# A change to a kernel

A Trainium2 kernel in raw Bass. Each change is traced through the code before it is run; then its result is given, and at the end why.

## The inputs

From the reference program:

~~~python
D_MODEL = 1024
BATCH = 1
SEQ = 512
DEPTH = 1
D_MIX = D_MODEL
RWKV_WIDTH = D_MIX // 2
RWKV_HEAD_DIM = 64
RWKV_HEADS = RWKV_WIDTH // RWKV_HEAD_DIM
DECAY_LORA = 64
ICLR_LORA = 64
GATE_LORA = 128
GLA_V_WIDTH = D_MIX - RWKV_WIDTH
GLA_HEADS = 4
GLA_DV = GLA_V_WIDTH // GLA_HEADS
GLA_DK = GLA_DV // 2
GLA_K_WIDTH = GLA_HEADS * GLA_DK
GLA_GATE_LORA = 16
GLA_TAU = 16.0
GLA_CHUNK = 16
N_GROUPS = 4
EXPERTS_PER_GROUP = 8
N_EXPERTS = N_GROUPS * EXPERTS_PER_GROUP
TOP_K = 2
D_EXPERT = 512
MOE_BLOCK = 128
RMS_EPS = 1e-6
RWKV_GN_EPS = 64e-5
RWKV_SPLITS = (RWKV_WIDTH, RWKV_WIDTH, RWKV_WIDTH, DECAY_LORA, DECAY_LORA, ICLR_LORA, ICLR_LORA, GATE_LORA)
GLA_SPLITS = (GLA_K_WIDTH, GLA_K_WIDTH, GLA_V_WIDTH, GLA_GATE_LORA, GLA_GATE_LORA, GLA_V_WIDTH)
RWKV_COLS = sum(RWKV_SPLITS)
D_IN_PROJ = RWKV_COLS + sum(GLA_SPLITS)
DEPTH_2 = 2
GRID_W = 64
CTX_LEN = 256
N_EVEN = (DEPTH_2 + 1) // 2
N_ODD = DEPTH_2 // 2
RNN_WIDTH = D_MODEL // 2
LRU_HEADS = 8
LRU_C = 8.0
def setup_inputs(seed=0):
    out = dict(first_inputs(seed))
    for name, value in second_inputs(seed + 1).items():
        if name != "x":
            out[name + "_2"] = value
    return out
def setup_inputs(seed=0):
    import zlib
    import numpy as np
    out = dict(_drawn_inputs(seed))
    spreads = {}
    factors = {'rw_a0_f': 2.746,
     'rw_a0_b': 2.721,
     'rw_ln_b': 4.363,
     'moe_b_coarse': 6.249,
     'moe_b_fine': 4.809,
     'conv_a_b_2': 3.578,
     'lru_br_2': 64.0,
     'lru_bi_2': 40.948,
     'conv_b_b_2': 8.0,
     'filt_freq_2': 2.812,
     'cf_b1_2': 8.0,
     'cf_dw_b_2': 8.0,
     'cf_ln_g_2': 2.759,
     'cf_ln_b_2': 32.71,
     'cf_b2_2': 24.053,
     'rw_w2_f': 3.108,
     'rw_w2_b': 2.674,
     'norm2_g_2': 2.678}
    for name, (base, spread) in spreads.items():
        noise = np.random.default_rng([zlib.crc32(name.encode()), seed]).standard_normal(out[name].shape)
        drawn = base * np.exp(spread * noise) if base else spread * noise
        out[name] = jnp.asarray(drawn.astype(out[name].dtype))
    for name, factor in factors.items():
        out[name] = (out[name] * factor).astype(out[name].dtype)
    return out
~~~

## The kernel

This version passes the check below. Parts that the changes do not touch are left out, as marked.

~~~python
import math
from contextlib import ExitStack
import numpy as np
import concourse.bass as bass
from concourse import mybir
ALU = mybir.AluOpType
ACT = mybir.ActivationFunctionType
F32 = mybir.dt.float32
F32R = mybir.dt.float32r
I32 = mybir.dt.int32
U32 = mybir.dt.uint32
AX = mybir.AxisListType
# ... lines 13 to 29 left out
RW_CHUNK, RW_LEVELS = 64, 6
# ... lines 31 to 72 left out
    def up(self, by=1):
        self.n += by
        return self.sem, by
class Since:
    def __init__(self, counter, ahead=0):
        self.counter, self.base = counter, counter.n + ahead
    def up(self, by=1):
        return self.counter.up(by)
    def at(self, n):
        return self.counter.sem, self.base + n
# ... lines 83 to 123 left out
def shape_constants():
# ... lines 125 to 138 left out
    tok, to = row % RW_CHUNK, np.arange(RW_CHUNK)[None, :]
# ... lines 140 to 150 left out
    cols.add("reset", np.tile(np.arange(T) % RW_CHUNK != 0, (P, 1)))
# ... lines 152 to 166 left out
def build(nc, A, out, vec_at, const_at):
    ctx = ExitStack()
    with ctx:
# ... lines 170 to 177 left out
        def place(name, at, shape, dt=F32):
# ... lines 179 to 187 left out
        ident, ones, head_ones, before, spread = (table(n, P) for n in ("ident", "ones", "head_ones", "before", "spread"))
# ... lines 189 to 197 left out
        dve_step = signal("dve_step")
# ... lines 199 to 224 left out
        class SplitWeights:
# ... lines 226 to 252 left out
            def split_hi(self, act, i):
                if i >= len(self.units):
                    return
                at = slice(0, self.cols[i])
# ... lines 257 to 260 left out
            def split_lo(self, pool, first, end=None):
                for i in range(first, len(self.units) if end is None else end):
                    at = slice(0, self.cols[i])
                    pool.wait_ge(hi_done.sem, self.h0 + i + 1)
                    nc.gpsimd.tensor_tensor(self.lo[:, i % 2, :, at], self.raw[:, i % 2, :, at], self.hi[:, i % 2, :, at].bitcast(F32), ALU.subtract).then_inc(lo_done.sem, 1)
            def split_lo_unit(self, dve, i):
                if i >= len(self.units):
                    return
                at = slice(0, self.cols[i])
                dve.wait_ge(hi_done.sem, self.h0 + i + 1)
                nc.vector.tensor_tensor(self.lo[:, i % 2, :, at], self.raw[:, i % 2, :, at], self.hi[:, i % 2, :, at].bitcast(F32), ALU.subtract).then_inc(lo_done.sem, 1)
# ... lines 272 to 352 left out
        def project_first(W, rows, masks, masks_in, parts, proj, gla_q, gla_k, gla_v, gla_gl, gla_og, sums, back, reset, jobs):
            w, spans = w_first, first_spans
            def flat(t):
                return t.rearrange("p c n -> p (c n)")
# ... lines 357 to 372 left out
            with ExitStack() as st:
# ... lines 374 to 383 left out
                spare = [flat(proj[:, 2 * t:2 * t + 2, :]) for t in range(KT)]
# ... lines 385 to 393 left out
                with nc.Block() as block:
# ... lines 395 to 409 left out
                    def _(pe):
# ... lines 411 to 418 left out
                        for last in W.product_pair([ps[:, 0, :], ps[:, 1, :]], 0, parts, slice(0, T), lambda k: pe.wait_ge(*x_lo.at(max(k + 1, 2)))):
                            last.then_inc(*mm_done.up())
                        for i, (u, j, kind, idx) in enumerate(tiles):
# ... lines 422 to 438 left out
                            else:
                                if i in starts:
                                    W.ready(pe, u)
                                if kind == "v":
                                    last = W.product(ps[:, i % 8, 0:UNIT_COLS], u, 0, parts, slice(idx * P, (idx + 1) * P), swap=True)
                                else:
                                    last = W.product(ps[:, i % 8, :], u, j, parts, slice(0, T))
                            last.then_inc(*mm_done.up())
                    @block.scalar
                    def _(act):
# ... lines 449 to 459 left out
                        for k in range(KD):
                            act.wait_ge(*turned.at(k + 1))
                            nc.scalar.activation(parts[0][:, k, :], ps[:, k, :], ACT.Copy, scale=vcol("ln1_w", k)).then_inc(*x_hi.up())
# ... lines 463 to 465 left out
                        for d, name in enumerate(("gla_gb_f", "gla_gb_b")):
                            ins = nc.scalar.activation(neg[:, 2 * d:2 * d + 2], vcol(name, 0, 2), ACT.Copy, scale=-1.0)
# ... lines 468 to 471 left out
                        for i, (u, j, kind, idx) in enumerate(tiles):
# ... lines 473 to 478 left out
                            elif kind == "qk":
                                dst = gla_q if idx < 2 else gla_k
                                ins = nc.scalar.activation(dst[:, idx % 2, :], src, ACT.Copy, scale=GLA_DK ** -0.5 if idx < 2 else 1.0)
# ... lines 482 to 486 left out
                            elif kind == "z":
                                at = 2 * j + idx
                                nc.scalar.activation(sums[:, at, :], src, ACT.Relu, bias=neg[:, at:at + 1], scale=-1.0)
# ... lines 490 to 497 left out
                            if i == z_end:
                                act.wait_ge(act_evac.sem, a0 + i + 1)
                                alink(nc.scalar.activation(flat(back), flat(back), ACT.Exp, scale=-1.0))
                                nc.scalar.activation(flat(back), flat(back), ACT.Ln, bias=1.0).then_inc(gates.sem, 1)
# ... lines 502 to 505 left out
                    def _(dve):
# ... lines 507 to 519 left out
                        for k in range(KD):
                            dve.wait_ge(*x_hi.at(k + 1))
                            V.scalar_tensor_tensor(parts[1][:, k, :], ps[:, k, :], vcol("ln1_w", k), parts[0][:, k, :].bitcast(F32), ALU.mult, ALU.subtract).then_inc(*x_lo.up())
# ... lines 523 to 525 left out
                        V.tensor_tensor(gl_parts[1][:], w_gl[:], gl_parts[0][:].bitcast(F32), ALU.subtract).then_inc(*gl_split.up())
                        for i, (u, j, kind, idx) in enumerate(tiles):
                            if kind == "rwkv":
# ... lines 529 to 531 left out
                                vlink(nc.vector.scalar_tensor_tensor(dst, dst, 0.5, p, ALU.mult, ALU.subtract))
# ... lines 533 to 535 left out
                            if i == z_end + 2:
                                dve.wait_ge(gates.sem, 1)
                                vlink(nc.vector.tensor_tensor(flat(back), flat(back), flat(sums), ALU.add))
                            if i in (z_end + 3, z_end + 4):
                                d = i - z_end - 3
                                way = slice(None, None, -1) if d else slice(None)
# ... lines 542 to 544 left out
                            if i == z_end + 5:
                                blocks = [x.rearrange("p c (b i) -> p (c b) i", i=GLA_SUB) for x in (back, sums)]
                                mid = blocks[1][:, :, GLA_SUB // 2:GLA_SUB // 2 + 1]
                                nc.vector.tensor_tensor(blocks[0], blocks[1], mid.to_broadcast([P, 4 * T // GLA_SUB, GLA_SUB]), ALU.subtract)
# ... lines 549 to 572 left out
                        if j % 2:
                            act.wait_ge(mm_done.sem, m0 + j + 1)
                            nc.scalar.activation(dst[:, n, :], ps[:, j % 8, 0:src.shape[1] * P], ACT.Copy).then_inc(*act_evac.up())
                @block.vector
                def _(dve):
                    for j, (src, dst, n) in enumerate(jobs):
                        if j % 2 == 0:
                            dve.wait_ge(mm_done.sem, m0 + j + 1)
                            nc.vector.tensor_copy(dst[:, n, :], ps[:, j % 8, 0:src.shape[1] * P]).then_inc(*dve_evac.up())
        def rwkv_inputs(proj, kk, w2, a2, g2, kd_sum, bufs, spare, reset):
            r_, k_, v_ = proj[:, 0:4, :], proj[:, 4:8, :], proj[:, 8:12, :]
            qt, rt, kt, bt, tot, v_back = (bufs[n] for n in ("q", "r", "k", "b", "tot", "v_back"))
            sq = kt[:, 1]
            decay = math.exp(-0.5)
            w0_at, a0_at = ("rw_w0_f", "rw_w0_b"), ("rw_a0_f", "rw_a0_b")
            def flat(t):
# ... lines 589 to 601 stand in the diff
                        for to, name in ((w2[0:64, :], "rw_w2_f"), (w2[64:128, :], "rw_w2_b"), (a2[0:64, :], "rw_a2_f"), (a2[64:128, :], "rw_a2_b")):
                            sp.dma_start(to, A[name]).then_inc(*here.up(16))
                        sp.dma_start(g2[:], A["rw_g2"]).then_inc(*gate_here.up(16))
                        sp.wait_ge(*here.at(64))
                        sp.wait_ge(*gate_here.at(16))
                    @block.tensor
                    def _(pe):
                        def head_sums(c):
                            pe.wait_ge(*squared.at(c + 1))
                            nc.tensor.matmul(ps[32 * c:32 * c + 32, 0, :], head_ones[:, 0:P:4], sq[:, c, :], start=True, stop=True).then_inc(*summed.up())
                        def low_w(d, c):
                            rows = slice(64 * d, 64 * d + 64)
                            nc.tensor.matmul(ps[:, 4 + c, :], w2[rows, c * P:(c + 1) * P], proj[rows, 12, :], start=True, stop=True).then_inc(*low_done.up())
                        def low_a(d, c, bank):
                            rows = slice(64 * d, 64 * d + 64)
# ... lines 617 to 627 left out
                        for c in range(CT):
                            r = slice(32 * c, 32 * c + 32)
# ... lines 630 to 637 left out
                    def _(act):
                        def sigmoids(d, which):
                            for c in range(CT):
                                n = (2 * d + which) * CT + c
                                bank = c if d and which else 4 + c
                                act.wait_ge(*low_done.at(n + 1))
                                nc.scalar.activation((sgs, as_)[which][d][:, c, :], ps[:, bank, :], ACT.Sigmoid, bias=vcol((w0_at, a0_at)[which][d], c)).then_inc(*sig_done.up())
                        def gains(d):
                            act.wait_ge(*kept.at(1))
                            act.wait_ge(*sig_done.at((2 * d + 2) * CT))
                            for c in range(CT):
                                ins = nc.scalar.activation(kds[d][:, c, :], as_[d][:, c, :], ACT.Identity, bias=keep[:, c:c + 1], scale=vcol("rw_k_a", c))
                            ins.then_inc(*kd_done.up())
                        def decays(d):
                            act.wait_ge(*scanned.at(d + 1))
# ... lines 653 to 663 stand in the diff
                        nc.scalar.activation(proj[:, 12, :], proj[:, 12, :], ACT.Tanh).then_inc(*tanh_done.up())
                        act.wait_ge(*summed.at(CT))
                        nc.scalar.activation(sq[:, 0, :], ps[:, 0, :], ACT.Sqrt).then_inc(*rooted.up())
                        sigmoids(0, 0)
                        sigmoids(0, 1)
                        nc.scalar.activation(proj[:, 14, :], proj[:, 14, :], ACT.Sigmoid)
                        gains(0)
                        sigmoids(1, 0)
                        sigmoids(1, 1)
# ... lines 673 to 679 stand in the diff
                    def _(dve):
                        V = nc.vector
                        def scan(d):
                            for c in range(CT):
                                dve.wait_ge(*sig_done.at(2 * d * CT + c + 1))
# ... lines 685 to 693 stand in the diff
                        def gated(d):
# ... lines 695 to 708 stand in the diff
                        V.tensor_scalar(keep[:], vcol("rw_k_a", 0, CT), -1.0, 1.0, ALU.mult, ALU.add).then_inc(*kept.up())
                        dve.wait_ge(*rooted.at(1))
# ... lines 711 to 717 stand in the diff
                        keys(0)
                        scan(1)
# ... lines 720 to 726 stand in the diff
                        vlink(V.tensor_tensor(flat(kd_sum), flat(kd_sum), flat(kd2), ALU.add))
                        for c in range(CT):
                            V.scalar_tensor_tensor(kd_sum[:, c, :], r_[:, c, :], vcol("rw_r_k", c), kd_sum[:, c, :], ALU.mult, ALU.mult)
        def rwkv_scan(bufs, v_, y, masks, side):
            C, N_STEP, BLK, TOP = RW_CHUNK, T // RW_CHUNK, 2 * CT, RW_LEVELS - 1
            qt, rt, kt, bt, tot, v_back = (bufs[n] for n in ("q", "r", "k", "b", "tot", "v_back"))
            X2, Z2, N2, RB2, RK2, S2, vt2, diag2 = (bufs[n] for n in ("X", "Z", "N", "RB", "RK", "S", "v_tok", "diag"))
            U, BT, rhs, sa, b_tok, k_tok = (bufs[n] for n in ("U", "BT", "rhs", "sa", "b_tok", "k_tok"))
            same, strict, incl = masks["same64"], masks["strict64"], masks["incl64"]
            first, first_t = masks["level0"], masks["level0_t"]
            rows = (slice(0, C), slice(C, 2 * C))
            blocks = [(d, c) for d in range(2) for c in range(CT)]
            def level(l):
                return masks["levels"][:, (l - 1) * (C // 2):l * (C // 2)]
            def part(ap, l, which):
# ... lines 742 to 779 left out
            with ExitStack() as st:
                pe_did, dve_did, act_did, pool_did = (signal("rw_" + n) for n in ("pe", "dve", "act", "pool"))
                later = Modulation(st, side, at=(SCAN_AT["mod_w"], SCAN_AT["mod_silu"]))
                with nc.Block() as block:
# ... lines 784 to 787 left out
                    def _(pe):
# ... lines 789 to 795 left out
                        for i, job in enumerate(jobs):
# ... lines 797 to 800 left out
                            at = slice(j * C, (j + 1) * C)
# ... lines 802 to 877 left out
                    def y_at(j, d):
                        at = slice(j * C, (j + 1) * C)
# ... lines 880 to 894 left out
                                    pool.wait_ge(dve_did.sem, done_at[("S", j - 1, 0, 0)][1])
# ... lines 896 to 913 left out
                    def _(dve):
                        tt, sided = nc.vector.tensor_tensor, 0
                        dve.wait_ge(pool_did.sem, 1)
                        for i, job in enumerate(jobs):
# ... lines 918 to 921 left out
                            X, Z, N, RB, RK = (x[j % 2] for x in (X2, Z2, N2, RB2, RK2))
                            mine = slice(d * CT, (d + 1) * CT)
# ... lines 924 to 956 left out
        def rwkv_output(proj, y, kd_sum, g2, ahead):
            v_ = proj[:, 8:12, :]
            with ExitStack() as st:
# ... lines 960 to 962 left out
                with nc.Block() as block:
# ... lines 964 to 971 left out
                    def _(pe):
# ... lines 973 to 981 left out
                        for c in range(CT):
                            r = slice(32 * c, 32 * c + 32)
# ... lines 984 to 1013 left out
        def gla_mixer(q, k, v, sums, back, og, o, both):
            NT, C, N, HALF = 2, GLA_CHUNK, GLA_N, GLA_SUB
            limit = math.exp(GLA_CLAMP)
            rows = (slice(0, 64), slice(64, 128))
            def flat(t):
                return t.rearrange("p c n -> p (c n)")
# ... lines 1020 to 1023 left out
            with ExitStack() as st:
# ... lines 1025 to 1033 left out
                mean, root, scale = (sbuf(st, "g_" + n, [P, N * NT]) for n in ("mean", "root", "scale"))
                to_end, exped, scaled_k, kt_ps, kt_sb, att_ps, att_sb, u_ps, state, qc_sb = (signal("gla_" + n) for n in ("to_end", "exped", "scaled", "kt_ps", "kt_sb", "att_ps", "att_sb", "u_ps", "state", "qc_sb"))
# ... lines 1036 to 1038 left out
                MULT = {(d, name): 4 * d + j + 1 for d in range(2) for j, name in enumerate(("kc", "own", "q", "cross"))}
# ... lines 1040 to 1047 left out
                with nc.Block() as block:
                    @block.tensor
                    def _(pe):
                        mm = nc.tensor.matmul
                        for d in range(2):
# ... lines 1053 to 1063 left out
                            pe.wait_ge(exped.sem, EXP[(d, "again")])
# ... lines 1065 to 1115 left out
                    def _(act):
                        act_exp = nc.scalar.activation
                        for d in range(2):
                            act_exp(flat(way(ek, d)), flat(way(back, d)), ACT.Exp, scale=1.0 / GLA_TAU).then_inc(exped.sem, 1)
                            act.wait_ge(to_end.sem, 2 * d + 1)
                            act_exp(flat(way(kc, d)), flat(way(kc, d)), ACT.Exp, scale=1.0 / GLA_TAU).then_inc(exped.sem, 1)
                            act_exp(flat(way(eq, d)), flat(way(back, d)), ACT.Exp, scale=-1.0 / GLA_TAU).then_inc(exped.sem, 1)
                            act.wait_ge(to_end.sem, 2 * d + 2)
                            act_exp(flat(way(ex, d)), flat(way(ex, d)), ACT.Exp, scale=1.0 / GLA_TAU).then_inc(exped.sem, 1)
                            act.wait_ge(scaled_k.sem, MULT[(d, "own")])
                            nc.scalar.activation(slots(d)[:, :, 0 if d else 3, :], slots(d)[:, :, 2 if d else 1, :], ACT.Copy).then_inc(exped.sem, 1)
# ... lines 1127 to 1129 left out
                        alink(act_exp(flat(qc), flat(sums), ACT.Exp, scale=-1.0 / GLA_TAU))
# ... lines 1131 to 1133 left out
                        ins.then_inc(exped.sem, 1)
# ... lines 1135 to 1145 left out
                    def _(dve):
                        V = nc.vector
                        for d in range(2):
                            end = chunks(sums, d)[:, :, 0:1] if d else chunks(sums, d)[:, :, C - 1:C]
                            V.tensor_tensor(chunks(kc, d), chunks(sums, d), end.to_broadcast([P, NT * N, C]), ALU.subtract).then_inc(to_end.sem, 1)
# ... lines 1151 to 1153 left out
                            V.tensor_tensor(way(ex, d).rearrange("p c (n i) -> p (c n) i", i=HALF), src, anchor.to_broadcast([P, NT * N, HALF]), ALU.subtract).then_inc(to_end.sem, 1)
                        for d in range(2):
                            dve.wait_ge(exped.sem, EXP[(d, "kc")])
                            V.tensor_tensor(flat(way(kc, d)), flat(way(kc, d)), flat(k), ALU.mult).then_inc(scaled_k.sem, 1)
                            split = [x.rearrange("p c (n b i) -> p (c n) b i", b=2, i=HALF) for x in (way(ek, d), k[:, :, :])]
                            V.scalar_tensor_tensor(slots(d)[:, :, 2 * d:2 * d + 2, :], split[0], limit, split[1], ALU.min, ALU.mult).then_inc(scaled_k.sem, 1)
                            dve.wait_ge(exped.sem, EXP[(d, "eq")])
                            V.scalar_tensor_tensor(flat(way(eq, d)), flat(way(eq, d)), limit, flat(q), ALU.min, ALU.mult).then_inc(scaled_k.sem, 1)
                            dve.wait_ge(exped.sem, EXP[(d, "ex")])
# ... lines 1163 to 1183 left out
                        dve.wait_ge(exped.sem, EXP["z"])
                        chain(0)
                        for d in range(2):
                            ins = V.tensor_tensor(flat(way(qc, d)), flat(way(qc, d)), flat(q), ALU.mult)
# ... lines 1188 to 1190 left out
                        for j in range(5):
                            if j < 4:
                                at = slice(4 * j, 4 * j + 4)
# ... lines 1194 to 1196 left out
                            if j > 0:
                                at = slice(4 * (j - 1), 4 * j)
                                n0 = N - 2 * j
                                dve.wait_ge(rooted.sem, j)
                                vlink(V.reciprocal(scale[:, at], root[:, at]))
                                to = on[:, n0:n0 + 2, :, :].rearrange("p n c i -> p (n c) i")
                                V.tensor_tensor(to, ps[:, j - 1, :].rearrange("p (g i) -> p g i", i=P), scale[:, at].unsqueeze(2).to_broadcast([P, 4, P]), ALU.mult).then_inc(normed.sem, 1)
                        for j, half in enumerate((1, 0)):
                            dve.wait_ge(turned.sem, j + 1)
                            at = slice(half * 4 * C, (half + 1) * 4 * C)
# ... lines 1207 to 1219 left out
        route_src_lo = signal("route_src_lo")
        route_shift_done = signal("route_shift_done")
        route_x_based = signal("route_x_based")
        route_x_done = signal("route_x_done")
        route_xw_done = signal("route_xw_done")
        route_sq_done = signal("route_sq_done")
        route_total_done = signal("route_total_done")
        route_bias_here = signal("route_bias_here")
        route_scored = signal("route_scored")
        route_ms_done = signal("route_ms_done")
        route_root_done = signal("route_root_done")
        route_rstd_done = signal("route_rstd_done")
        route_lg_done = signal("route_lg_done")
# ... lines 1233 to 1237 left out
        class Residual:
            BANKS, LOGITS, SUMS = 6, 6, 7
            ROW_BANKS = (2, 3, 4, 5, 0, 1, SUMS, LOGITS)
            def __init__(self, tag, region, W, src, h_hi, h_lo, norm, n_log, gate=None, bias=None, side=None):
# ... lines 1242 to 1257 left out
                self.src_lo = Since(route_src_lo)
                self.shift_done = Since(route_shift_done)
                self.x_based = Since(route_x_based)
                self.x_done = Since(route_x_done)
                self.xw_done = Since(route_xw_done)
                self.sq_done = Since(route_sq_done)
                self.total_done = Since(route_total_done)
                self.bias_here = Since(route_bias_here)
                self.scored = Since(route_scored)
                self.ms_done = Since(route_ms_done)
                self.root_done = Since(route_root_done)
                self.rstd_done = Since(route_rstd_done)
                self.lg_done = Since(route_lg_done)
# ... lines 1271 to 1334 left out
            def scalar_rows(self, act, first, end):
                if first == 0:
                    act.wait_ge(*self.rstd_done.at(1))
                for j in range(first, end):
# ... lines 1339 to 1343 left out
                    nc.scalar.activation(row, ps[:, self.ROW_BANKS[j], :], ACT.Copy, scale=self.rstd[:, n:n + 1]).then_inc(*self.row_out.up())
                    act.wait_ge(*self.row_out.at(j + 1))
                    nc.scalar.activation(self.dealt(self.h_hi, n, half), row.rearrange("q (p k) -> q p k", k=KD), ACT.Copy).then_inc(*self.row_hi.up())
            def gpsimd(self, pool):
# ... lines 1348 to 1353 left out
                for j, (n, half) in enumerate(self.rows):
                    pool.wait_ge(*self.row_hi.at(j + 1))
                    row = self.row[:, j % 4, :].rearrange("q (p k) -> q p k", k=KD)
                    nc.gpsimd.tensor_tensor(self.dealt(self.h_lo, n, half), row, self.dealt(self.h_hi, n, half).bitcast(F32), ALU.subtract).then_inc(*self.row_lo.up())
# ... lines 1358 to 1361 left out
            def tensor_tiles(self, pe, bias_rows):
# ... lines 1363 to 1366 left out
                for m in range(KD):
# ... lines 1368 to 1372 left out
                    W.product(ps[:, m % self.BANKS, :], m // self.per, (m % self.per) * P, self.parts, slice(0, T), arrived=arrived).then_inc(*mm_done.up())
# ... lines 1374 to 1398 left out
            def vector_tiles(self, dve, route_bias=None):
# ... lines 1400 to 1404 left out
                for k in range(KD):
                    dve.wait_ge(*self.src_hi.at(k + 1))
                    V.tensor_tensor(self.parts[1][:, k, :], self.src[:, k, :], self.parts[0][:, k, :].bitcast(F32), ALU.subtract).then_inc(*self.src_lo.up())
# ... lines 1408 to 1435 left out
        def residual_route_first(R, region, rankm, wts, cnt, load_ahead):
# ... lines 1437 to 1457 left out
            with nc.Block() as block:
# ... lines 1459 to 1478 left out
                def _(act):
                    R.scalar_tiles(act)
                    act.wait_ge(dve_out.sem, v0 + 1)
                    nc.scalar.activation(t4[:], t4[:], ACT.Exp).then_inc(*act_out.up())
                    R.scalar_rows(act, 0, 3)
                    act.wait_ge(dve_out.sem, v0 + 2)
                    nc.scalar.activation(col["e2"][:], col["e2"][:], ACT.Exp).then_inc(*act_out.up())
                    R.scalar_rows(act, 3, 2 * KT)
                @block.vector
                def _(dve):
# ... lines 1489 to 1492 left out
                    V.tensor_tensor(t4[:], coarse, over(col["m"][:], NG), ALU.subtract).then_inc(*dve_out.up())
# ... lines 1494 to 1508 left out
                    V.tensor_tensor(col["e2"][:], col["m2"][:], col["m1"][:], ALU.subtract).then_inc(*dve_out.up())
# ... lines 1510 to 1528 left out
        def count_overflows(region, cnt, over_one, over_first, over_int):
# ... lines 1530 to 1543 left out
            tt(cux[:], cum[:], nov[:], ALU.subtract)
# ... lines 1545 to 1550 left out
            tt(over_first[:], overflows, over_first[:], ALU.subtract)
# ... lines 1552 to 1556 left out
        def residual_route_choice(l, R, region, shift, rankm, wts, load_ahead):
# ... lines 1558 to 1568 left out
            with nc.Block() as block:
# ... lines 1570 to 1593 left out
                def _(act):
                    R.scalar_tiles(act)
                    act.wait_ge(dve_out.sem, v0 + 1)
                    nc.scalar.activation(lg[:], lg[:], ACT.Exp).then_inc(*act_out.up())
                    R.scalar_rows(act, 0, 2 * KT)
                @block.vector
                def _(dve):
# ... lines 1601 to 1606 left out
                    V.tensor_tensor(lg[:], lg[:], col[:].unsqueeze(2).to_broadcast([P, KT, E]), ALU.subtract).then_inc(*dve_out.up())
# ... lines 1608 to 1628 left out
        def experts_pass(tag, ring, h_hi, h_lo, rankm, wts, n_exp, w_gate, w_up, w_down, ff, out_gate, shift=None, extra=None):
# ... lines 1630 to 1712 left out
            def load_quarter(sp, i, group, q):
                s = slot(i, group == 0)
                at = slice(q * 1024, (q + 1) * 1024)
# ... lines 1716 to 1723 left out
            def run(region, aside=None, load_also=None):
# ... lines 1725 to 1779 left out
                with nc.Block() as block:
# ... lines 1781 to 1809 left out
                    def _(pe):
                        def group(g, first_group=False, last_group=False):
# ... lines 1812 to 1863 left out
                            for p in range(PAIRS):
# ... lines 1865 to 1923 left out
                                def down(w, f, at, half):
                                    for x in range(2):
                                        rows = slice(x * SLOTS, (x + 1) * SLOTS)
# ... lines 1927 to 1966 left out
                    def _(act):
# ... lines 1968 to 1970 left out
                        def group(g, last_group):
                            def after_pe(*job):
                                act.wait_ge(mm.sem, g * NM + job_at[job])
                            for p in range(PAIRS):
# ... lines 1975 to 1983 left out
                                for half in range(2):
                                    if last_group and p == PAIRS - 1:
                                        act.wait_ge(*half_done.at(half + 1))
                                    nc.scalar.activation(Y_hi[:, half * 512:(half + 1) * 512], ps[:, DOWN + half, :], ACT.Copy, scale=w_slot[:]).then_inc(act_did.sem, 1)
# ... lines 1988 to 1995 left out
                    def _(dve):
# ... lines 1997 to 2002 left out
                        def group(g, first_group=False, last_group=False):
# ... lines 2004 to 2011 left out
                            for p in range(PAIRS):
# ... lines 2013 to 2030 left out
                                for half in range(2):
                                    after_act("hi", p, half)
                                    at = slice(half * 512, (half + 1) * 512)
                                    nc.vector.scalar_tensor_tensor(Y_lo[:, at], ps[:, DOWN + half, :], w_slot[:], Y_hi[:, at].bitcast(F32), ALU.mult, ALU.subtract).then_inc(dve_did.sem, 1)
# ... lines 2035 to 2048 left out
        def overflow_pass(h_hi, h_lo, rankm, wts, over_one, over_first, over_int, load_also):
# ... lines 2050 to 2052 left out
            with ExitStack() as st:
# ... lines 2054 to 2077 left out
                with nc.Block() as block:
# ... lines 2079 to 2141 left out
                    def _(dve):
                        n = blocks(dve)
                        with dve.If(n > 0):
                            with dve.Fori(0, N_OVER) as o:
                                with dve.If(o < n):
# ... lines 2147 to 2159 left out
                                    done("shift", V.tensor_tensor(r_o[:], r_o[:], over_first[:, bass.ds(o, 1)].to_broadcast([P, KT]), ALU.subtract))
# ... lines 2161 to 2179 left out
        class EvenInputs:
# ... lines 2181 to 2193 left out
            def run(self, gate, xa, hy, gates, rate, state, jobs):
# ... lines 2195 to 2243 left out
                with nc.Block() as block:
# ... lines 2245 to 2248 left out
                    def _(pe):
                        def product(i):
# ... lines 2251 to 2253 left out
                            if kind == "ctx":
                                arrived = (lambda k: pe.wait_ge(ctx_lo.sem, k + 1)) if i == 0 else None
                                last = W.product(bank(i)[:, 0:CTX], u, half * P, hc_parts, slice(0, CTX), arrived=arrived)
                            else:
                                arrived = (lambda k: pe.wait_ge(*x_lo.at(k + 1))) if i == nth[("x", 0, 0, 4)] else None
                                last = W.product(bank(i), u, half * P, parts, slice(0, T), arrived=arrived)
# ... lines 2260 to 2295 left out
                    def _(act):
# ... lines 2297 to 2334 left out
                        for i, (kind, u, half, col) in enumerate(tiles):
                            evacuate(i)
                            if i == 3:
                                alink(nc.scalar.activation(e[:], lam, ACT.Abs))
                                alink(nc.scalar.activation(e[:], e[:], ACT.Exp, scale=-1.0))
# ... lines 2340 to 2344 left out
                            if kind == "gate" and u == 1 and half == CT - 1:
                                act.wait_ge(lru_gated.sem, 1)
                                act.wait_ge(act_evac.sem, a0 + i + 1)
                                for j in range(n_j):
                                    ins = nc.scalar.activation(th[:, j, :], r[:, j, :], ACT.Tanh, scale=rate[:, 1, j:j + 1])
                                ins.then_inc(*act_out.up())
                            if i == last_gelu:
                                act.wait_ge(act_out.sem, act0 + 2)
                                for j in range(n_j):
                                    ins = nc.scalar.activation(r[:, j, :], r[:, j, :], ACT.Exp, scale=rate[:, 0, j:j + 1])
# ... lines 2355 to 2359 left out
                    def _(dve):
# ... lines 2361 to 2391 left out
                        def low(k):
                            dve.wait_ge(*x_hi.at(k + 1))
                            V.scalar_tensor_tensor(parts[1][:, k, :], dst[:, k % 3, :], mods[0][:, k:k + 1], parts[0][:, k, :].bitcast(F32), ALU.add, ALU.subtract).then_inc(*x_lo.up())
# ... lines 2395 to 2402 left out
                        def rates():
                            dve.wait_ge(act_out.sem, act0 + 1)
                            vlink(V.scalar_tensor_tensor(e[:], lam, 0.0, e[:], ALU.min, ALU.subtract))
                            V.tensor_scalar(rate[:, 0, :], e[:], LRU_C, None, ALU.mult)
                            V.tensor_scalar(rate[:, 1, :], e[:], -LRU_C, None, ALU.mult).then_inc(lru_gated.sem, 1)
                        def scan(j):
                            way = slice(None, None, -1) if j >= CT else slice(None)
# ... lines 2410 to 2448 left out
                    def _(pool):
                        for k in range(KD):
                            pool.wait_ge(ctx_hi.sem, k + 1)
                            nc.gpsimd.tensor_tensor(hc_parts[1][:, k, :], hc[:, k % HC, :], hc_parts[0][:, k, :].bitcast(F32), ALU.subtract).then_inc(ctx_lo.sem, 1)
# ... lines 2453 to 2455 left out
                        for d in range(2):
                            mine = slice(d * CT, (d + 1) * CT)
# ... lines 2458 to 2466 left out
        def whole_spectrum(low, mirror, even, odd, q):
            nc.vector.tensor_tensor(low, even, odd, ALU.add)
            if q == 0:
                return nc.vector.tensor_tensor(mirror, even, odd, ALU.subtract)
            return nc.vector.tensor_tensor(mirror, odd, even, ALU.subtract)
        def lru_and_filters(xa, gates, rate, start, total, spec, Kc, Ks, at):
# ... lines 2473 to 2498 left out
            with nc.Block() as block:
# ... lines 2500 to 2538 left out
                def _(act):
# ... lines 2540 to 2558 left out
                    for j in range(n_j):
                        nc.scalar.activation(th[:, j, :], r[:, j, :], ACT.Tanh, scale=rate[:, 1, j:j + 1]).then_inc(*act_out.up())
                    act.wait_ge(act_out.sem, a0 + 3 * n_j)
                    for j in range(n_j):
                        nc.scalar.activation(r[:, j, :], r[:, j, :], ACT.Exp, scale=rate[:, 0, j:j + 1]).then_inc(*act_out.up())
# ... lines 2564 to 2570 left out
                def _(dve):
# ... lines 2572 to 2580 left out
                    def window(o, t):
# ... lines 2582 to 2588 left out
                        V.tensor_tensor(fdiff[o][:, t, :], both[:, t % 2, 0, :], both[:, t % 2, 1, :], ALU.subtract).then_inc(f_window.sem, 1)
# ... lines 2590 to 2598 left out
                    def scan(j):
# ... lines 2600 to 2602 left out
                        way = slice(None, None, -1) if j >= CT else slice(None)
# ... lines 2604 to 2633 left out
        def hyena_conv(o, z, to, gates, spec, inv, inv_here, Kc, Ks, ahead, at):
            with ExitStack() as st:
# ... lines 2636 to 2646 left out
                with nc.Block() as block:
# ... lines 2648 to 2682 left out
                    def _(dve):
# ... lines 2684 to 2690 left out
                        def product(f, cols):
                            at = slice(f, None, HF)
# ... lines 2693 to 2698 left out
                            V.tensor_tensor(y0, y0, p0, ALU.subtract)
                            vlink(V.tensor_tensor(y1, y1, p1, ALU.add))
                        def fold(cols):
                            low, high = slice(0, HF), slice(HF, KT)
                            V.tensor_tensor(B[:, 0, 0, :, cols], Y[:, 0, low, cols], Y[:, 0, high, cols], ALU.add)
                            V.tensor_tensor(B[:, 0, 1, :, cols], Y[:, 1, low, cols], Y[:, 1, high, cols], ALU.subtract)
                            V.tensor_tensor(B[:, 1, 0, :, cols], Y[:, 0, low, cols], Y[:, 0, high, cols], ALU.subtract)
                            V.tensor_tensor(B[:, 1, 1, :, cols], Y[:, 1, low, cols], Y[:, 1, high, cols], ALU.add).then_inc(*dve_out.up())
                        strips = [slice(n * per * P, (n + 1) * per * P) for n in range(CT // per)]
# ... lines 2708 to 2765 left out
        def conformer(W, u, acc, at, shift, ahead, loaded):
# ... lines 2767 to 2781 left out
            with nc.Block() as block:
# ... lines 2783 to 2791 left out
                def _(pe):
# ... lines 2793 to 2806 left out
                    for m in range(KD):
# ... lines 2808 to 2810 left out
                        if m == 0:
                            for last in W.product_pair([bank(0, 0), bank(0, 1)], 0, parts, slice(0, T), lambda k: pe.wait_ge(*in_lo.at(k + 1))):
                                last.then_inc(*mm_done.up())
                        else:
                            for half in range(2):
                                W.product(bank(m, half), m, half * P, parts, slice(0, T)).then_inc(*mm_done.up())
# ... lines 2817 to 2853 left out
                def _(dve):
# ... lines 2855 to 2857 left out
                    def low(k):
                        dve.wait_ge(*in_hi.at(k + 1))
                        V.scalar_tensor_tensor(parts[1][:, k, :], u[:, k, :], shift(k), parts[0][:, k, :].bitcast(F32), ALU.add, ALU.subtract).then_inc(*in_lo.up())
# ... lines 2861 to 2885 left out
                    for c in range(KD):
                        V.tensor_tensor(acc[:, c, :], acc[:, c, :], ps[:, MEAN, :], ALU.subtract).then_inc(centred.sem, 1)
# ... lines 2888 to 2894 left out
        def norm_and_store(gain, gain_here):
            with ExitStack() as st:
# ... lines 2897 to 2904 left out
                with nc.Block() as block:
# ... lines 2906 to 2927 left out
                    def _(dve):
                        V = nc.vector
                        dve.wait_ge(gain_here.sem, 16)
                        for t in range(KT):
                            at = slice(t, t + 1)
# ... lines 2933 to 2937 left out
                            for half in range(2):
                                to = slice(half * 512, (half + 1) * 512)
# ... lines 2940 to 2946 left out
        with ExitStack() as blk1:
            mix = sbuf(blk1, "mix", [P, 2 * CT, T])
            with ExitStack() as mixers:
                first_mask = const_at["base_end"] + 1
                mk = sbuf(mixers, "masks", [P, A["consts"].shape[1] - first_mask])
                sizes = {"both64": 2 * RW_CHUNK, "same64": RW_CHUNK, "strict64": RW_CHUNK, "incl64": RW_CHUNK, "level0": RW_CHUNK, "level0_t": RW_CHUNK,
                         "levels": (RW_LEVELS - 1) * RW_CHUNK // 2, "reset": T}
# ... lines 2954 to 2967 left out
                with ExitStack() as rwkv:
# ... lines 2969 to 2971 left out
                    kk = sbuf(rwkv, "rw_kk", [P, CT, T])
                    kd_sum = sbuf(rwkv, "rw_kd_sum", [P, CT, T])
                    with ExitStack() as scan:
                        bufs = {n: sbuf(scan, "rw_" + n, [P, 2, CT, T]) for n in ("q", "r", "k", "b")}
                        bufs["v_back"] = sbuf(scan, "rw_v_back", [P, CT, T])
                        bufs["tot"] = sbuf(scan, "rw_tot", [P, T // RW_CHUNK, 2 * CT])
                        rwkv_inputs(proj, kk, w2, a2, g2, kd_sum, bufs, mix[:, 0:CT, :], masks["reset"])
                        def again(t, n):
                            return [t.rearrange("p c n -> p (c n)")[:, m * T:(m + 1) * T].rearrange("p (h i) -> p h i", i=RW_CHUNK) for m in range(n)]
                        old = again(proj[:, 0:8, :], 8) + again(kk[:, :, :], 4)
                        for n in ("X", "Z", "N", "RB", "RK", "v_tok"):
                            bufs[n] = [old.pop(), old.pop()]
                        for n in ("S", "diag"):
                            bufs[n] = [sbuf(scan, "rw_" + n, [P, 2 * CT, RW_CHUNK]) for _ in range(2)]
                        bufs["U"] = {l: sbuf(scan, "rw_U", [P, 2 * CT, RW_CHUNK]) for l in range(1, RW_LEVELS)}
                        for n in ("BT", "rhs", "sa", "b_tok", "k_tok"):
                            bufs[n] = sbuf(scan, "rw_" + n, [P, 2 * CT, RW_CHUNK])
# ... lines 2989 to 2991 left out
            with ExitStack() as moe:
# ... lines 2993 to 3009 left out
                N = EvenInputs(NORM_AT)
# ... lines 3011 to 3074 left out
def more_layout(a, ins):
# ... lines 3076 to 3085 left out
    for j, name in enumerate(("lru_wr_2", "lru_wi_2")):
        for h in range(8):
            at = slice(64 * (h % 2), 64 * (h % 2) + 64)
# ... lines 3089 to 3101 left out
~~~

## The check

Each version is built for the chip and then run in the instruction-level simulator with its race detector on. The run must end, and the outputs must be finite and agree with the reference within bounds. A version can fail by a data race, a semaphore race, a deadlock, NaN or inf, wrong values, a read of memory that it has not written, or a refusal by the build. The simulator fills memory that was never written with NaN and refuses most reads of bytes that still belong to an earlier tile.

## Change 1, to the kernel above

~~~diff
--- before.py
+++ after.py
@@ -589,13 +589,13 @@
                 return t[:, :, :].rearrange("p c n -> p (c n)")
             squared, summed, inverted, spreaded, scaled_keys = (Since(x) for x in (route_sq_done, route_scored, route_rstd_done, route_row_done, route_xw_done))
             tanh_done, low_done, sig_done, rooted, kd_done, exped = (Since(x) for x in (route_row_out, mm_done, route_row_hi, route_root_done, route_bias_here, act_out))
-            kept, scanned, subbed, ex_read, decayed = (Since(x) for x in (route_ms_done, route_total_done, route_src_lo, route_x_done, route_lg_done))
+            kept, scanned, ex_read, decayed = (Since(x) for x in (route_ms_done, route_total_done, route_x_done, route_lg_done))
             here, gate_here = Since(inputs_in), Since(route_weights_here)
             with ExitStack() as st:
                 sg, cc, ex, a_, kd2 = (sbuf(st, "rw_" + n, [P, CT, T]) for n in ("sg", "cc", "ex", "a", "kd"))
                 keep = sbuf(st, "rw_keep", [P, CT])
                 sgs, ccs, as_, kds = (sg, spare), (cc, v_back), (a_, qt[:, 1]), (kd_sum, kd2)
-                EX, SG, CC, TOT = 1, 2, 3, 4
+                EX, CC, TOT = 1, 2, 3
                 with nc.Block() as block:
                     @block.sync
                     def _(sp):
@@ -653,11 +653,9 @@
                             if d:
                                 act.wait_ge(*ex_read.at(1))
                             nc.scalar.activation(flat(ex), flat(ccs[d]), ACT.Exp, scale=decay).then_inc(*exped.up())
-                            act.wait_ge(*subbed.at(d + 1))
-                            nc.scalar.activation(flat(sgs[d]), flat(sgs[d]), ACT.Exp, scale=-decay).then_inc(*exped.up())
-                            act.wait_ge(*exped.at(4 * d + EX))
+                            act.wait_ge(*exped.at(3 * d + EX))
                             nc.scalar.activation(flat(ccs[d]), flat(ccs[d]), ACT.Exp, scale=-decay).then_inc(*exped.up())
-                            act.wait_ge(*exped.at(4 * d + CC))
+                            act.wait_ge(*exped.at(3 * d + CC))
                             ends = ccs[d][:, :, 0:T:RW_CHUNK] if d else ccs[d][:, :, RW_CHUNK - 1:T:RW_CHUNK]
                             to = tot[:, :, d * CT:(d + 1) * CT].rearrange("p n c -> p c n")
                             nc.scalar.activation(to[:, :, ::-1] if d else to, ends, ACT.Copy).then_inc(*exped.up())
@@ -673,7 +671,7 @@
                         decays(0)
                         gains(1)
                         decays(1)
-                        act.wait_ge(*exped.at(4 + TOT))
+                        act.wait_ge(*exped.at(3 + TOT))
                         act.wait_ge(*decayed.at(2))
                         nc.scalar.activation(v_back[:, :, ::-1], v_[:, :, :], ACT.Copy)
                     @block.vector
@@ -685,9 +683,8 @@
                                 x, s = (ccs[1][:, c, ::-1], sgs[1][:, c, ::-1]) if d else (cc[:, c, :], sg[:, c, :])
                                 ins = V.tensor_tensor_scan(x, reset, s, 0.0, ALU.mult, ALU.add)
                             ins.then_inc(*scanned.up())
-                        def less_own(d):
-                            dve.wait_ge(*scanned.at(d + 1))
-                            V.tensor_tensor(flat(sgs[d]), flat(ccs[d]), flat(sgs[d]), ALU.subtract).then_inc(*subbed.up())
+                        def chunked(x):
+                            return x.rearrange("p c (n i) -> p c n i", i=RW_CHUNK)
                         def keys(d):
                             dve.wait_ge(*kd_done.at(d + 1))
                             vlink(V.tensor_tensor(flat(kds[d]), flat(kds[d]), flat(k_), ALU.mult))
@@ -695,14 +692,16 @@
                             V.tensor_tensor(flat(as_[d]), flat(as_[d]), flat(kk), ALU.mult)
                         def products(d):
                             q, r, k, b = ((x[:, d, :, ::-1] if d else x[:, d]) for x in (qt, rt, kt, bt))
-                            dve.wait_ge(*exped.at(4 * d + EX))
+                            dve.wait_ge(*exped.at(3 * d + EX))
                             vlink(V.tensor_tensor(k, kds[d][:, :, :], ex[:, :, :], ALU.mult))
                             V.scalar_tensor_tensor(b, as_[d][:, :, :], -1.0, ex[:, :, :], ALU.mult, ALU.mult).then_inc(*ex_read.up())
-                            dve.wait_ge(*exped.at(4 * d + SG))
+                            dve.wait_ge(*exped.at(3 * d + TOT))
+                            V.tensor_tensor(r, r_[:, :, :], ccs[d][:, :, :], ALU.mult)
                             dve.wait_ge(*ex_read.at(d + 1))
-                            V.tensor_tensor(q, kk[:, :, :], sgs[d][:, :, :], ALU.mult)
-                            dve.wait_ge(*exped.at(4 * d + TOT))
-                            V.tensor_tensor(r, r_[:, :, :], ccs[d][:, :, :], ALU.mult).then_inc(*decayed.up())
+                            own, one_earlier, start = (slice(0, -1), slice(1, None), slice(-1, None)) if d else (slice(1, None), slice(0, -1), slice(0, 1))
+                            q, c, x = chunked(q), chunked(ccs[d][:, :, :]), chunked(kk[:, :, :])
+                            V.tensor_tensor(q[:, :, :, own], x[:, :, :, own], c[:, :, :, one_earlier], ALU.mult).then_inc(*decayed.up())
+                            V.tensor_copy(q[:, :, :, start], x[:, :, :, start])
                         for c in range(CT):
                             vlink(V.tensor_scalar(kk[:, c, :], k_[:, c, :], vcol("rw_k_k", c), None, ALU.mult))
                             V.tensor_tensor(sq[:, c, :], kk[:, c, :], kk[:, c, :], ALU.mult).then_inc(*squared.up())
@@ -711,7 +710,6 @@
                         vlink(V.tensor_scalar(sq[:, 0, :], sq[:, 0, :], 1e-12, None, ALU.max))
                         V.reciprocal(sq[:, 1, :], sq[:, 0, :]).then_inc(*inverted.up())
                         scan(0)
-                        less_own(0)
                         for c in range(CT):
                             dve.wait_ge(*spreaded.at(c + 1))
                             V.tensor_tensor(kk[:, c, :], kk[:, c, :], ps[:, c, :], ALU.mult).then_inc(*scaled_keys.up())
@@ -720,7 +718,6 @@
                         dve.wait_ge(*scaled_keys.at(CT))
                         gated(0)
                         products(0)
-                        less_own(1)
                         keys(1)
                         gated(1)
                         products(1)
~~~

### Trace

1. The diff in order.
 - `subbed` (on `route_src_lo`) disappears. Stage numbers become `EX, CC, TOT = 1, 2, 3`.
 - `decays(d)`: the Exp over `sgs[d]` and its wait on `subbed` go. The waits become `3 * d + EX` and `3 * d + CC`.
 - The ScalarE tail waits `exped.at(3 + TOT)` before it writes `v_back`.
 - VectorE: `less_own` goes and `chunked` is new.
 - `products(d)`: `r` moves ahead of `q`. `q` becomes a shifted product over `ccs[d]` plus a `tensor_copy` of chunk starts. `decayed` is now raised by the shifted product.
 - The two calls of `less_own` are removed.

2. Semaphore counts on `exped`. Each `decays(d)` now holds three increments: Exp into `ex`, Exp in place on `ccs[d]`, Copy into `tot`. For d=0 the values are 1, 2, 3; for d=1 they are 4, 5, 6. The waits are 3*0+1=1, 2 and 3, then 4, 5 and 6, and the tail waits 3+3=6. Every target is the value raised by the intended instruction. `act_out` ends 2 lower than before, and `route_src_lo` 2 lower. Users such as `self.src_lo = Since(route_src_lo)` take `counter.n` as their base when built, so the absolute change does not reach them.

3. Can the engines wait on each other? ScalarE runs `decays(0)` (needs `scanned` 1), `gains(1)`, then `decays(1)` (needs `scanned` 2 and `ex_read` 1). VectorE raises `scanned` 1 in `scan(0)` and 2 in `scan(1)`, which stands before `products(0)`. `products(0)` needs `exped` 1 and 3, both from `decays(0)`, and raises `ex_read` 1. `products(1)` needs 4 and 6. The PE part is untouched. No cycle.

4. Is the shifted value the right one? Before, `sgs` became cc - own, and Exp with -decay gave the decay before the token. In `scan(0)`, x[t] = reset[t]*x[t-1] + s[t], with reset zero at t % 64 == 0. So cc[t] - s[t] = cc[t-1] inside a chunk, and 0 at its first token.
 - Token 1: q[1] = kk[1]*exp(-decay*cc[0]), from own `slice(1, None)` and one_earlier `slice(0, -1)`.
 - Token 63: uses c[62].
 - Token 64: chunk 1, i=0, covered by start `slice(0, 1)`. q = kk, factor exp(0)=1.
 - Last token 511: chunk 7, i=63, uses c[510].
 Each chunk gets 63 + 1 elements, with no gap.

5. The backward direction. `scan(1)` walks `ccs[1][:, c, ::-1]`, so natural token n sits at scan position 511-n, and reset zeros fall on n = 511, 447, ..., 63. The token one earlier in scan order is n+1. `own` is i = 0..62, `one_earlier` i = 1..63, `start` i = 63. Token 0 uses c[1], token 62 uses c[63], token 63 gets kk, token 510 uses c[511], and token 511 gets kk. `q` is `qt[:, 1, :, ::-1]`, whose view index n is storage 511-n, as for `r`, so the operands share natural indexing. Values agree up to rounding.

6. Does `c` hold the exponential when read? The in-place Exp on `ccs[d]` raises `exped` to 3d+2. The Copy into `tot` only reads `ccs[d]`, and raises 3d+3. VectorE waits 3d+3 before both `r` and `q`. That is the post-Exp content, and the old `sgs` Exp is no longer needed.

7. Are the operand shapes legal? The shifted product has free dims 4, 8, 63. For d=1 the output steps are 512, -64, -1, and c and n cannot merge. The partition count is separate from the step pairs. The Trainium skill's page on DVE scalar operands describes the tensor-tensor layout as three 3-D patterns, so three free dims fit. The start copy has 4, 8, 1. All operands are fp32 in SBUF, and partition 0 starts each. Splitting one dimension with step -1 into -64 and -1 is well defined.

8. Alias question: `as_[1]` is `qt[:, 1]`, the bytes `q` overwrites. Could `q` overwrite them before `b` has read them? `b` carries `.then_inc(*ex_read.up())`. VectorE then waits `ex_read.at(d + 1)`, which is 2 for d=1, before the shifted product and the copy. The wait still precedes both writers. `r` in front of it writes `rt[:, d]`, which no name in the alias tuple covers.

9. What else did the removed waits order? `less_own(0)` waited `scanned.at(1)` and read `cc` and `sg` on VectorE. Later VectorE work on `kk` is ordered by the vlinked scaling, then `spreaded` and `scaled_keys.at(CT)`. `less_own(1)` waited `scanned.at(2)`; nothing in `keys(1)`, `gated(1)` or the first two products reads `ccs[1]`. ScalarE itself waits `scanned.at(d + 1)` before its first read of `ccs[d]`. Its in-place Exp had `subbed` to protect a VectorE read that no longer exists, and its own earlier read into `ex` is covered by `exped` 3d+1.

10. `v_back` is `ccs[1]`, overwritten by ScalarE at the end. Its readers are `ex` Exp, Exp in place, the `tot` Copy, `r`, and the shifted `q`. The first three are covered by `exped` 6. `decayed` is raised twice, by the shifted product of d=0 and d=1. Does reaching 2 cover `r`, which carries no increment? `r` is issued before the product on VectorE, which the Trainium skill's TensorE page calls strict FIFO. A wait on `ex_read` sits between them but concerns `b`. The increment rides the later instruction of the same queue, the pattern that `gains` uses with `ins.then_inc`. The last copy reads only `kk`, so its lack of an increment leaves `v_back` safe.

11. The copy at the end of `products(0)` writes `qt[:, 0]` starts, disjoint from the product's elements. The next VectorE work, `keys(1)`, touches `kds[1]` and `k_`. After `products(1)` the `kd_sum` add and scaling do not touch `qt`. No read of `q` occurs inside this block; `rwkv_scan` opens another one.

12. `sgs[d]` is now only written by the sigmoids and read by the scans. `spare` and `sg` get no new writer. Memory use does not change. Names: `own`, `one_earlier`, `start`, `c`, `x` are local to `products`, and `q` is rebound after its last unchunked use.

13. Weighing. Counts, aliases and both directions close. The riskiest new access is the shifted read of `ccs[1]` against ScalarE's final write of `v_back`, closed by `.then_inc(*decayed.up())` on that product and `act.wait_ge(*decayed.at(2))`. A small doubt stays on the uncounted `r` read and on the reversed four-dimensional view in the build. The forecast is a pass.

Verdict before the run: it passes the check (chance of passing: 88 in 100).

### Result

The version passed the check. It also gave the right result on a Trainium2 chip.

## Why change 1 passed

A near version failed with a data race:

~~~text
RaceCondition: Single-core race (core 0)
WRITE(s_rw_q) without proper synchronization with prior op READ(s_rw_q) which is DVE instruction #283, but this WRITE is only synchronized with DVE instructions through #282.
Prior Instruction I-2373 : DVE TensorScalarPtr wait:S[dve_step]>=53 out=[dt.float32@s_rw_b_set+2559:[[4096, 128], [512, 4], [-1, 512]]] in=[dt.float32@s_rw_q_set+2048:[[4096, 128], [1, 2048]], -1, dt.float32@s_rw_ex_set:[[2048, 128], [1, 2048]]] op0=AluOpType.mult reverse0=False op1=AluOpType.mult reverse1=False apply_transpose=False is_tensor_scalar_addr=False is_scalar_tensor_tensor=True is_tensor_tensor_scan=False negate_second_output=False  update:S[route_x_done]++1
[cut]
~~~

From that version to this one:

~~~diff
--- before.py
+++ after.py
@@ -698,4 +698,5 @@
                             dve.wait_ge(*exped.at(3 * d + TOT))
                             V.tensor_tensor(r, r_[:, :, :], ccs[d][:, :, :], ALU.mult)
+                            dve.wait_ge(*ex_read.at(d + 1))
                             own, one_earlier, start = (slice(0, -1), slice(1, None), slice(-1, None)) if d else (slice(1, None), slice(0, -1), slice(0, 1))
                             q, c, x = chunked(q), chunked(ccs[d][:, :, :]), chunked(kk[:, :, :])
~~~

The fragile place is `q` for d=1. `as_` is `(a_, qt[:, 1])`, so the product into `b` reads the bytes that the new shifted product and the `tensor_copy` write. The order is kept by `dve.wait_ge(*ex_read.at(d + 1))`: `b` raises `ex_read` to 2 at d=1, and the wait precedes both writers.

The near version lacks that line. Its message names the read: out at `s_rw_b_set+2559` (2048+511, reversed), in at `s_rw_q_set+2048`, update `route_x_done`, which is `ex_read`. This is DVE instruction #283, while the write is synchronized only through #282. The write is cut from the message; it is likely the shifted product. Having `r` between them did not order the pair. The rule comes from the message: on VectorE, same-engine issue order is no synchronization. The Trainium skill's VectorE page likewise denies that DRAIN makes a same-engine read-after-write safe; it does not treat this write-after-read.

The values hold because `cc[t] - s[t]` equals `cc[t-1]` inside a chunk and 0 at its start, where `q` is `kk`. In the backward direction the neighbour is n+1 and the start is i=63. The `exped` targets 1 to 6 match three increments per direction.

The trace in hindsight. The forecast was right. Step 8 decided it: it found `as_[1]` in `qt[:, 1]` and the wait for 2 ahead of both writers. Step 13 ranked the `v_back` overwrite above this alias as the riskiest, though the near version broke at the alias. Step 10 closes `r` on FIFO order and a later increment; the pass and the message's wording "through #282" support that for the checker. Step 11 rests on the block boundary ordering the uncounted last copy before `rwkv_scan`, whose readers are left out. The result settles the doubts about `r` and about the build accepting the reversed view with three free dimensions.

To carry over. When a rewritten VectorE product gets a new place in the queue, check whether its output buffer is an alias of an input that a preceding VectorE instruction reads, and that a semaphore wait on that reader's increment or a later VectorE instruction's, or an explicit drain, stands before the first writer.
